# A change to a kernel

A Trainium2 kernel in raw Bass. Each change is traced through the code before it is run; then its result is given, and at the end why.

## The inputs

From the reference program:

~~~python
D_MODEL = 1024
BATCH = 1
SEQ = 512
DEPTH = 2
CHUNK = 64
N_MIXERS = 2
GLA_HEADS = 4
GLA_DK = D_MODEL // 2
GLA_DV = D_MODEL
GLA_DK_HEAD = GLA_DK // GLA_HEADS
GLA_DV_HEAD = GLA_DV // GLA_HEADS
GLA_GATE_RANK = 16
GLA_GATE_TAU = 16.0
GLA_IN_WIDTH = 2 * GLA_DK + 2 * GLA_DV + GLA_GATE_RANK
ATT_HEADS = 16
ATT_HEAD_DIM = D_MODEL // ATT_HEADS
LEFT_CHUNKS = 8
BAND = (LEFT_CHUNKS + 1) * CHUNK
MAX_REL = 128
N_REL = 2 * MAX_REL + 1
D_FF = 4 * D_MODEL
DEEPNORM_ALPHA = (2.0 * DEPTH) ** 0.25
DEEPNORM_BETA = (8.0 * DEPTH) ** -0.25
LN_EPS = 1e-5
RMS_EPS = 1e-6
NEG_INF = -1e30
N_GLA_LAYERS = (DEPTH + 1) // 2
N_ATT_LAYERS = DEPTH // 2
HGRN_HEADS = 4
HGRN_KEY = 128
HGRN_VAL = 128
HGRN_KW = HGRN_HEADS * HGRN_KEY
HGRN_VW = HGRN_HEADS * HGRN_VAL
HGRN_CHUNK = 64
POOL_WINDOWS = (2, 4, 8, 16)
POOL_GROUP = 128
POOL_WIDTH = POOL_GROUP * len(POOL_WINDOWS)
FOX_HEADS = 16
FOX_HEAD_DIM = 64
FOX_WIDTH = FOX_HEADS * FOX_HEAD_DIM
FOX_BLOCK = 128
N_ODD = DEPTH // 2
def setup_inputs(seed=0):
    out = dict(first_inputs(seed))
    for name, value in second_inputs(seed + 1).items():
        if name != "x":
            out[name + "_2"] = value
    return out
def setup_inputs(seed=0):
    import zlib
    import numpy as np
    out = dict(_drawn_inputs(seed))
    spreads = {}
    factors = {'gla_b_gk': 6.422,
     'gla_g_norm': 8.0,
     'att_b_in': 7.44,
     'att_rel_bias': 7.17,
     'norm_g_2': 2.943,
     'ada_b_2': 2.992,
     'hgrn_lb_2': 7.488,
     'hgrn_onorm_g_2': 7.82,
     'pool_scale_2': 8.0,
     'fox_qnorm_g_2': 8.0,
     'fox_knorm_g_2': 8.0}
    for name, (base, spread) in spreads.items():
        noise = np.random.default_rng([zlib.crc32(name.encode()), seed]).standard_normal(out[name].shape)
        drawn = base * np.exp(spread * noise) if base else spread * noise
        out[name] = __import__('jax').numpy.asarray(drawn.astype(out[name].dtype))
    for name, factor in factors.items():
        out[name] = (out[name] * factor).astype(out[name].dtype)
    return out
~~~

## The kernel

This version passes the check below. Parts that the changes do not touch are left out, as marked.

~~~python
from contextlib import ExitStack
import concourse.bass as bass
from concourse import mybir
F32 = mybir.dt.float32
F32R = mybir.dt.float32r
U32 = mybir.dt.uint32
ALU = mybir.AluOpType
ACT = mybir.ActivationFunctionType
AX = mybir.AxisListType.X
P = 128
SEQ = 512
D = 1024
ST = SEQ // P
KT = D // P
COLS = 512
HK = 4
# ... lines 17 to 34 left out
for _name, _rows in [("b_ada", DEPTH * 48), ("ln_g", 32), ("ln_b", 32), ("gla_b_gk", 4), ("gla_g_norm", 8),
# ... lines 36 to 40 left out
def build(nc, T, out):
# ... lines 42 to 46 left out
    with ctx:
        banks = ctx.enter_context(nc.psum_tensor("bank", [P, 8, COLS], F32))
        bank = [banks[:, i, :] for i in range(8)]
# ... lines 50 to 56 left out
        tok = sb("tok", [P, ST, D])
# ... lines 58 to 84 left out
        gate1 = sb("gate1", [P, D], where=first)
        gate2 = sb("gate2", [P, D], where=first)
        vec_ld = sem("vec_ld")
        def col(name, k=0, n=1):
            return cols[:, ROWS[name] + k:ROWS[name] + k + n]
        base, J = {}, 0
        PANELS = [("gla_in", 6), ("gla_out", 2), ("ff0", None), ("att_in", 6), ("att_out", 2), ("ff1", None),
# ... lines 92 to 97 left out
        W = {"gla_in": kview(T["gla_w_in"][0]), "gla_out": kview(T["gla_w_out"][0]),
             "att_in": kview(T["att_w_in"][0]), "att_out": kview(T["att_w_out"][0]),
# ... lines 100 to 108 left out
        w_used = sem("w_used")
        dve_step = sem("dve_step")
# ... lines 111 to 115 left out
        TS = {}
        for n, _ in PANELS:
            if n in ("att_out", "odd_out"):
                continue
            s = {"in": "in_", "out": "mid_"}.get(n.split("_")[-1], "hid_") + n
            TS[s] = {"k0": KT * len(TS), "tok_ready": sem("tok_ready_" + s), "bank_free": sem("bank_free_" + s), **shared}
        tile_done, tile0, var_made, sd_made = sem("tile_done"), {}, sem("var_made"), sem("sd_made")
        PHASE0 = {"att_in": 3, "odd_in": 5}
        tiles = 0
        for n, c in PANELS:
            if c:
                tile0[n] = tiles
                tiles += 3 * PHASE0[n] + 10 if n in PHASE0 else 3 * c
        norm0 = {n: ST * i for i, n in enumerate(("gla_out", "ff0", "att_out", "ff1"))}
# ... lines 130 to 141 left out
        def sp_column_half(sp, name, half, at):
            j = base[name] + 2 * PHASE0[name] + half
# ... lines 144 to 171 left out
        def first_half(pe, j, kind, free, free_at, ts, before={}):
            for k, t in WAVE:
                if (k, t) in before:
                    before[k, t]()
                if t == 0:
                    low_ready(pe, j, k)
                    pe.wait_ge(ts["bank_free"], k + 1)
                if k == 0:
                    pe.wait_ge(free, free_at + t + 1)
                mm = pe_tile(pe, bank[t][:, :], 0, k, k, t, kind, k == 0, False,
                             (ts["xT_ready"], ts["k0"] + k + 1) if t == 0 else None)
# ... lines 183 to 194 left out
        def pe_panel(pe, j, bk, kind, free, free_at, ts, first, last, between=None):
            if first:
                first_half(pe, j, kind, free, free_at, ts, {(3, 2): between} if between else {})
            for t, h in LAST_FIRST if last else [(t, h) for h in range(1 if first else 0, 2) for t in range(ST)]:
                if h == 0:
                    pe.wait_ge(free, free_at + t + 1)
                for k in range(HK):
                    if t == 0:
                        low_ready(pe, j + h, k)
                        if first:
                            pe.wait_ge(ts["xT_ready"], ts["k0"] + HK + k + 1)
# ... lines 206 to 210 left out
        def pe_panels(pe, name, ts, runs, between=None):
            s = TS[ts]
            i0 = 0
            for kind, pairs in runs:
                def pair(i):
                    for b in range(2):
                        pe_panel(pe, base[name] + 4 * i + 2 * b, 4 * b, kind[b], s["bank_free"], 8 * i + 4 * b, s,
                                 b == 0 and isinstance(i, int), b == 1 and kind == "NN", between)
# ... lines 219 to 229 left out
        def act_evac(act, name, ts, i, fn):
            for b in range(2):
                act_ahead(act, name, 2 * i + b, 0)
                for t in range(4):
                    if t == 3 and b == 0:
                        act_ahead(act, name, 2 * i, 1)
                    wait_tile(act, name, 2 * i + b, t)
                    fn(b, t, bank[4 * b + t]).then_inc(TS[ts]["bank_free"], 1)
            act_ahead(act, name, 2 * i + 1, 1)
        def pe_turn_x(pe, k):
            for t in range(ST):
                mm = pe.transpose(bank[k][:, t * P:t * P + P], x[:, t, k * P:k * P + P], ident[:, :])
            mm.then_inc(TS["in_gla_in"]["tr_done"], 1)
        def pe_second_columns(pe):
            pe.wait_ge(ada0_used, 2 * KT)
            pe.wait_ge(lohi_made, 1)
            pe_modcols(pe, acc0, [b + HK for b in FIRST_COLS], KT - 1, mod_done)
        def pe_transposes_gla(pe):
            s = TS["mid_gla_out"]
            for k in range(KT):
                pe.wait_ge(s["tok_ready"], 1 + k // HK)
                if k == 0:
                    pe.wait_ge(mod_made, 4)
                elif k in (2, 3):
                    pe.wait_ge(g_sem["g"], ST + k + 1)
                for t in range(ST):
                    mm = pe.transpose(bank[k][:, t * P:t * P + P], gg[:, t, k * P:k * P + P], ident[:, :])
                mm.then_inc(s["tr_done"], 1)
        def pe_transposes_hgrn(pe, ks):
            s = TS["mid_even_out"]
            for k in ks:
                if k in (0, 3, KT - 1):
                    pe.wait_ge(s["tok_ready"], {0: 1, 3: 2, KT - 1: 3}[k])
                elif k == 2:
                    pe.wait_ge(h_sem["pc"], 4)
                at = k * P - 3 * P if 3 <= k < KT - 1 else COLS + min(k, 3) * P
# ... lines 266 to 279 stand in the diff
            for k in range(KT):
                if k == min(ahead, HK) and between:
# ... lines 282 to 288 stand in the diff
            s = TS[ts]
            for k in range(KT):
                if k == HK and at_half:
                    at_half()
                act.wait_ge(s["tr_done"], s["k0"] + k + 1)
                if ts == "in_gla_in" and k == 0:
                    act.wait_ge(lohi_made, 1)
                elif ts == "in_gla_in" and k == HK:
                    act.wait_ge(mod_made, 1)
                elif ts == "hid_ff1" and k == 0:
                    act.wait_ge(mod_made, 7)
                if k >= 2:
                    act.wait_ge(s["xT_ready"], s["k0"] + k - 1)
                kw = {}
                if scale is not None:
                    kw["scale"] = scale(k)
                if bias is not None:
                    kw["bias"] = bias(k)
                act.activation(u32[:, k % 2], bank[k][:, :], ACT.Identity, **kw).then_inc(s["u_made"], 1)
                act.activation(xT[:, 0, k], bank[k][:, :], ACT.Identity, **kw).then_inc(s["bank_free"], 1)
        def dve_split_x(dve, ts, k):
            s = TS[ts]
            dve.wait_ge(s["u_made"], s["k0"] + k + 1)
            dve.wait_ge(s["bank_free"], k + 1)
            dve.tensor_tensor(xT[:, 1, k], u32[:, k % 2], xT[:, 0, k].bitcast(F32), ALU.subtract)\
               .then_inc(s["xT_ready"], 1)
        def dve_transposed(dve, ts, at_half=None):
            for k in range(KT):
                if k == HK and at_half:
                    at_half()
                dve_split_x(dve, ts, k)
# ... lines 320 to 372 left out
        def pe_ff(pe, l):
            s = FS[f"ff{l}"]
            b = base[f"ff{l}"]
            ts = TS[f"hid_ff{l}"]
            def up(m, peel=False):
                j = b if peel else b + 4 * m - 2
                if peel:
                    first_half(pe, j, "T", ts["bank_free"], 0, ts)
                for h in range(1 if peel else 0, 2):
                    for t in range(4):
                        if h == 0:
                            pe.wait_ge(s["sq_done"], 4 * m - 4 + t + 1)
                        for k in range(HK):
                            if t == 0:
                                low_ready(pe, j + h, k)
                            if peel and t == 0:
                                pe.wait_ge(ts["xT_ready"], ts["k0"] + HK * h + k + 1)
# ... lines 390 to 394 left out
            def down_tile(h, j, slot, t, bk, start=True, stop=True, columns=()):
                for k in range(HK):
                    if t == 0:
                        low_ready(pe, j, k)
                    for q, (a, c) in enumerate(PASSES):
                        n = 3 * k + q
                        if n < len(columns):
                            pe_modcols(pe, modacc[l], columns[n:n + 1], ST, mod_done if columns[n] == 15 else None)
# ... lines 403 to 414 left out
            def down_pair():
# ... lines 416 to 427 left out
                for t in range(ST):
                    for q, h in enumerate((hT[l], xT)):
                        columns = ()
                        if t == 0:
# ... lines 432 to 434 left out
                            columns = (range(12), range(12, 16))[q]
                        mm = down_tile(h, j + 2 + q, q, t, t, q == 0, q == 1, columns)
# ... lines 437 to 448 left out
            pe.wait_ge(mod_made, (5, 8)[l])
            for r, off in enumerate(mod_rows[l]):
                pe.wait_ge(s["acc_done"], 8 * (FB - 2) + 2 * r + 2)
                pe_modrow(pe, modacc[l], off, ST + 2 * r, mod_done)
            pe.wait_ge(s["acc_done"], 8 * (FB - 2) + 2 * ST)
            if l:
                pe_modcols(pe, modacc[l], range(24, 40), HK - 1, mod_done, at=SEQ - P)
# ... lines 456 to 494 left out
        def dve_ff(dve, l, cb, layers, gate, ln_at, before_pair, affine):
# ... lines 496 to 498 left out
            def square(m, ts=range(4)):
                for t in ts:
                    dve.wait_ge(s["relu_done"], 4 * m + t + 1)
                    dve.tensor_tensor(h32[l][:, t], bank[t][:, :], h32[l][:, t], ALU.mult).then_inc(s["sq_done"], 1)
            def residual(t, done):
                dve.tensor_tensor(tok[:, t], tok[:, t], lnrow[l][:, 0:1], ALU.mult).then_inc(res_done, 1)
                dve.wait_ge(res_done, 2 * ST * l + done + 1)
                dve.tensor_tensor(tok[:, t], tok[:, t], lnrow[l][:, 1:2], ALU.add).then_inc(res_done, 1)
# ... lines 507 to 525 left out
            def settle(n, t):
                c = slice(n * COLS, n * COLS + COLS)
                dchain(dve, dve.tensor_tensor(x[:, t, c], x[:, t, c], gate[:, c], ALU.mult))
                dchain(dve, dve.scalar_tensor_tensor(tok[:, t, c], tok[:, t, c], ALPHA, x[:, t, c], ALU.mult, ALU.add))
            def add_pair(n, t, settled=False):
# ... lines 531 to 537 left out
                if settled:
                    dve.tensor_tensor(z, y, gate[:, c], ALU.mult).then_inc(s["acc_done"], 1)
                    dve.wait_ge(s["acc_done"], 8 * (FB - 2) + m + 1)
                    dchain(dve, dve.tensor_tensor(tok[:, t, c], tok[:, t, c], z, ALU.add))
                else:
# ... lines 543 to 545 left out
                    dchain(dve, dve.scalar_tensor_tensor(tok[:, t, c], tok[:, t, c], ALPHA, z, ALU.mult, ALU.add))
                dve_statistics(dve, t, n)
            def ada(m, ks):
                acc = modacc[l][:, :].rearrange("p (l n) -> p l n", l=layers)[:, :, bass.ds(m * w, w)]
# ... lines 550 to 595 left out
        def pe_modcols(pe, acc, blocks, bk, done, wrap=6 * KT, at=0):
            for b in blocks:
                a = b % wrap * P
                mm = pe.matmul(bank[bk][:, at + b:at + b + 1], acc[:, a:a + P], ones[:, 0:1], start=True, stop=True)
            if done:
                mm.then_inc(done, 1)
# ... lines 602 to 615 left out
        def act_normalised(act, name, t, ready):
            act.wait_ge(var_made, norm0[name] + t + 1)
            achain(act, act_inverse_root(act, rstd[:, t:t + 1], mv[:, t, 1:2], sd[:, t:t + 1], 1.0, LN_EPS))
            achain(act, act.activation(shift[:, t:t + 1], negmean[:, t:t + 1], ACT.Identity, scale=rstd[:, t:t + 1]))
            for c in halves_of_last(t):
                act.activation(tok[:, t, c], tok[:, t, c], ACT.Identity, scale=rstd[:, t:t + 1], bias=shift[:, t:t + 1]).then_inc(ready, 1)
# ... lines 622 to 626 left out
        def dve_mix(dve, t, n, y, gate):
            c = slice(n * COLS, n * COLS + COLS)
            z = tok[:, t, c]
# ... lines 630 to 632 left out
        def dve_statistics(dve, t, n):
            dchain(dve, dve.bn_stats(stats[:, t, n], tok[:, t, n * COLS:n * COLS + COLS]))
            if n == 1:
                dchain(dve, dve.bn_aggr(mv[:, t], stats[:, t]))
                dve.tensor_scalar(negmean[:, t:t + 1], mv[:, t, 0:1], -1.0, None, ALU.mult).then_inc(var_made, 1)
        def dve_fold(dve, l, i, sh, sc):
            g, b = col("ln_g", (2 * l + i) * 8, 8), col("ln_b", (2 * l + i) * 8, 8)
# ... lines 640 to 643 left out
        def act_root(act, name, t):
            act.wait_ge(var_made, norm0[name] + t + 1)
            act_inverse_root(act, rstd[:, t:t + 1], mv[:, t, 1:2], sd[:, t:t + 1], 1.0, LN_EPS).then_inc(normed, 1)
        def act_rms(act, name, t):
# ... lines 648 to 650 left out
            for c in halves_of_last(t):
                act.activation(tok[:, t, c], x[:, t, c], ACT.Copy, scale=rms[:, t:t + 1]).then_inc(TS["in_" + name]["tok_ready"], 1)
# ... lines 653 to 661 left out
        def dve_residual(dve, l, tiles):
            for t in tiles:
                dchain(dve, dve.tensor_tensor(x[:, t], tok[:, t], lnrow[l][:, 0], ALU.mult))
# ... lines 665 to 671 left out
        ada_ring, modacc, hT, h32, htmp, lnrow, brow = {}, {}, {}, {}, {}, {}, {}
# ... lines 673 to 682 left out
        acc0 = tok[:, :, :].rearrange("p s d -> p (s d)")
# ... lines 684 to 701 left out
        for l in range(DEPTH):
            f_ctx = ExitStack()
            modacc[l] = sb(f"modacc{l}", [P, 6 * D], where=f_ctx)
# ... lines 705 to 713 left out
        aP = sb("aP", [P, 3, 2, SEQ], where=t_ctx)
# ... lines 715 to 719 left out
        aqr = sb("aqr", [P, 2, 2, SEQ], F32R, where=t_ctx)
        akr = sb("akr", [P, 2, 2, SEQ], F32R, where=t_ctx)
        aPT = sb("aPT", [P, 2, 2, SEQ], where=t_ctx)
# ... lines 723 to 727 left out
        o_hi["att_out"] = sb("att_o_hi", [P, KT, SEQ], F32R, where=t_ctx)
        o_lo["att_out"] = sb("att_o_lo", [P, KT, SEQ], F32R, where=t_ctx)
# ... lines 730 to 757 left out
        fcum, ft = gate1[0:HEADS, 0:SEQ], gate1[0:HEADS, SEQ:2 * SEQ]
# ... lines 759 to 788 left out
        mod_done, mod_made, lohi_made, gkT_done = sem("mod_done"), sem("mod_made"), sem("lohi_made"), sem("gkT_done")
# ... lines 790 to 813 left out
        def gla_pe(pe):
            s = g_sem
            free = TS["in_gla_in"]["bank_free"]
# ... lines 817 to 896 left out
            ts = TS["in_gla_in"]
            first_half(pe, base["gla_in"], "T", free, 0, ts,
                       {(1, 0): second_x, (2, 0): lambda: pe_turn_x(pe, KT - 2), (3, 1): lambda: pe_second_columns(pe)})
            pe.wait_ge(mod_made, 1)
            pe_turn_x(pe, KT - 1)
            for k in range(HK):
                low_ready(pe, base["gla_in"] + 1, k)
                pe.wait_ge(ts["xT_ready"], ts["k0"] + HK + k + 1)
# ... lines 905 to 915 left out
            for i in range(4 * 8):
# ... lines 917 to 932 left out
                if i == 22:
                    pe.wait_ge(ada0_used, 4 * KT)
                    pe.wait_ge(s["at"], GLA_H)
                    pe_modrow(pe, acc0, 2 * D, GLA_S, mod_done)
                if i == 23:
                    pe.wait_ge(ada0_used, 8 * KT)
                    pe.wait_ge(mod_made, 2)
                for b in COLUMNS_AT.get(i, ()):
                    mm = pe.matmul(bank[GLA_S][:, b:b + 1], acc0[:, b % (ST * KT) * P:b % (ST * KT) * P + P], ones[:, 0:1], start=True, stop=True)
                    if b == 39:
                        mm.then_inc(mod_done, 1)
                if i == 30:
                    pe.wait_ge(ada0_used, N0)
                    pe.wait_ge(mod_made, 3)
                    pe_modrow(pe, acc0, D, GLA_S, mod_done)
        def gla_act(act):
            s = g_sem
            free = TS["in_gla_in"]["bank_free"]
# ... lines 951 to 967 left out
            def softplus(h):
# ... lines 969 to 972 left out
                achain(act, act.activation(t, gla_pre(h), ACT.Abs, bias=col("gla_b_gk", h)))
# ... lines 974 to 1021 left out
        def gla_dve(dve, modulation):
# ... lines 1023 to 1027 left out
            def gates(h):
# ... lines 1029 to 1032 left out
                dchain(dve, dve.tensor_scalar(c, gla_pre(h), col("gla_b_gk", h), 0.0, ALU.add, ALU.min))
# ... lines 1034 to 1093 left out
            def row(r, gate_row):
                if r == 0:
                    dve.wait_ge(gate_ld, 32)
                dve.wait_ge(mod_done, 2 + 2 * r)
                dve_modrow(dve, gate_row, GLA_S)
                dve.sem_inc(mod_made, 1)
# ... lines 1100 to 1104 left out
            for i in range(4 * 8):
                if i == 29:
                    dve.wait_ge(mod_done, 3)
                    dve.tensor_tensor(modcol[:, 24:40], bank[GLA_S][:, 24:40], col("b_ada", 24, 16), ALU.add).then_inc(mod_made, 1)
# ... lines 1109 to 1133 left out
                if i == 22:
                    row(0, gate1)
# ... lines 1136 to 1150 left out
        D_BANK, O_BANK = 6, 7
        x_bank = lambda u: 2 * ((u + 1) % 3)
        PASSES = ((0, 0), (0, 1), (1, 0))
        both = {n: sem("att_" + n) for n in ("s", "mx", "ex", "nm", "tr", "pt", "pv", "hi", "ol", "split")}
        bt_ld = [sem("bt_ld0"), sem("bt_ld1")]
        ct_ld = [sem("ct_ld0"), sem("ct_ld1")]
        a_sem = {"u0": 0, **both}
        f_sem = {n: sem("fox_" + n) for n in ("normed", "sq", "ms", "ln", "rs", "fl", "z", "sp", "la", "cum", "lohi", "bf", "oh", "cw")}
        f_sem.update(both, u0=NU)
# ... lines 1160 to 1170 left out
        TWO, THREE, FOUR = (4,), (3, 6), (2, 4, 6)
        def turned_tiles(p, *cuts):
            return [("T", (p, i), c) for i, c in enumerate(cuts)]
        VALUES = [("N", t, ()) for t in range(ST)]
        ATT_IN = in_slots([turned_tiles(4, THREE, TWO), turned_tiles(5, THREE, TWO), VALUES,
# ... lines 1176 to 1180 left out
        def wait_slot_tile(eng, name, piece):
            half, last, done = piece[0], piece[7], piece[8]
            if last:
                eng.wait_ge(w_used, base[name] + 2 * PHASE0[name] + half + 1)
            else:
                eng.wait_ge(tile_done, tile0[name] + 3 * PHASE0[name] + done)
        def pe_slot_piece(pe, name, ts, piece, first_free):
            half, i, number, kind, _, k0, k1, last, _ = piece
            if k0 == 0:
                pe.wait_ge(TS[ts]["bank_free"], KT + ST * PHASE0[name] + number if number else first_free)
            for k in range(k0, k1):
                if i == 0 and k % 2 == 0:
                    low_ready(pe, base[name] + 2 * PHASE0[name] + half, k // 2)
                for n, (a, b) in enumerate(PASSES):
                    start, stop = k == 0 and n == 0, k == KT - 1 and n == 2
                    w = by_columns(wsp[:, half % 2, b])[:, k]
                    if kind == "T":
                        mm = pe.matmul(bank[D_BANK][:, :], w[:, i * P:i * P + P], xT[:, a, k, :], start=start, stop=stop)
                    else:
                        mm = pe.matmul(bank[D_BANK][:, 0:COLS // 2], xT[:, a, k, i * P:i * P + P], w, start=start, stop=stop)
# ... lines 1201 to 1203 left out
        def pe_piece(pe, name, ts, seq, bk, kind, h, t, free, free_at, order=range(ST)):
            s = TS[ts]
            if h == 0:
                pe.wait_ge(free, free_at + order[t] + 1)
            for k in range(HK):
                if t == 0:
                    low_ready(pe, base[name] + 2 * seq + h, k)
                if seq == 0 and t == 0:
                    pe.wait_ge(s["xT_ready"], s["k0"] + HK * h + k + 1)
                mm = pe_tile(pe, bank[bk + order[t]][:, :], h, k, HK * h + k, t, kind, h == 0 and k == 0, h == 1 and k == HK - 1)
            if t == 3:
                mm.then_inc(w_used, 1)
            elif h == 1:
                mm.then_inc(tile_done, 1)
        def pe_out_piece(pe, s, name, n, t, h):
            j = base[name] + 2 * n
            for k in range(HK):
                kk = HK * h + k
                if t == 0:
                    low_ready(pe, j + h, k)
                    if n == 0:
                        pe.wait_ge(s["ol"], s["u0"] // ST + kk + 1)
                for q, (a, b) in enumerate(PASSES):
                    mm = pe.matmul(bank[4 * n + t][:, :], (o_hi, o_lo)[a][name][:, kk, t * P:t * P + P], wsp[:, h, b, k, :],
                                   start=(kk == 0 and q == 0), stop=(kk == KT - 1 and q == 2))
            if t == 3:
                mm.then_inc(w_used, 1)
            elif h == 1:
                mm.then_inc(tile_done, 1)
        EARLY_OUT = {NU - 1: 0, NU: 1}
# ... lines 1234 to 1241 stand in the diff
            dchain(dve, dve.tensor_copy(hi, src))
            dve.tensor_tensor(lo, src, hi.bitcast(F32), ALU.subtract).then_inc(done, 1)
        def dve_split_of(dve, s, ring, src, p):
# ... lines 1245 to 1251 stand in the diff
                n = qt * P + P
                if qt == 0:
                    pe.wait_ge(s["split"], u0 // 2 + 2 * p + 2)
                if u == 1:
                    pe.wait_ge(TS[ts]["bank_free"], KT + ST * PHASE0[name])
                if u >= 3:
                    pe.wait_ge(s["pt"], u0 + u - 2)
                for i, (a, b) in enumerate(PASSES):
                    for j in range(2):
                        r = slice(j * HD, j * HD + HD)
                        mm = pe.matmul(bank[x_bank(u) + j][:, 0:n], qr[r, p % 2, a, qt * P:qt * P + P], kr[r, p % 2, b, 0:n],
                                       start=(i == 0), stop=(i == 2 and not mask), skip_group_check=True)
                if mask:
                    for i in range(2):
                        for j in range(2):
                            r = slice(j * HD, j * HD + HD)
                            mm = pe.matmul(bank[x_bank(u) + j][:, n - P:n], mask[0][r, i, :], mask[1][r, i, :], start=False, stop=(i == 1),
                                           skip_group_check=True)
                mm.then_inc(s["s"], 1)
            v_made = KT + ST * (PHASE0[name] - 1)
            if name == "odd_in":
                pe.wait_ge(TS[ts]["bank_free"], v_made + 2)
            scores(0)
            for u in range(NU + 2):
                if u in work:
# ... lines 1277 to 1285 stand in the diff
                    for j in range(2):
                        for kt in range(UNITS[w][1] + 1):
                            c = slice(kt * P, kt * P + P)
                            mm = pe.transpose(bank[x_bank(w) + j][:, c], pr[:, w % 3, j, c], ident[:, :])
                    mm.then_inc(s["tr"], 1)
                if u in work and u + 1 < NU:
                    scores(u + 1)
                if u >= 2:
                    w = u - 2
                    p, qt = UNITS[w]
                    pe.wait_ge(s["pt"], u0 + w + 1)
                    if qt == 0 and p:
                        pe.wait_ge(*o_read(p - 1))
                    if p >= PAIRS // 2:
                        pe.wait_ge(TS[ts]["bank_free"], v_free(name, p, qt))
                    for kt in range(qt + 1):
                        for j in range(2):
                            mm = pe.matmul(bank[O_BANK][j * HD:j * HD + HD, qt * P:qt * P + P],
                                           v[:, kt, (2 * p + j) * HD:(2 * p + j) * HD + HD], pt[:, w % 2, j, kt * P:kt * P + P],
                                           start=(kt == 0), stop=(kt == qt), skip_group_check=True)
                    mm.then_inc(s["pv"], 1)
                if u in EARLY_OUT:
                    pe_out_piece(pe, s, out_name, 0, EARLY_OUT[u], 0)
        def v_free(name, p, qt):
            before = 4 if p < 6 else {"att_in": 12, "odd_in": 10}[name]
            return KT + ST * PHASE0[name] + before + qt + 1
        def act_pairs(act, s, name, ts, work, pr, pt, mx, sm, evac, load, out_high, high_at):
            u0 = s["u0"]
            for u in range(NU + 4):
                if u >= 6 and u % ST == high_at:
                    out_high(u // ST - 1)
                if u < NU:
                    n = UNITS[u][1] * P + P
                    for j in range(2):
                        act.wait_ge(s["mx"], 2 * (u0 + u) + j + 1)
                        act.activation(pr[:, u % 3, j, 0:n], pr[:, u % 3, j, 0:n], ACT.Exp, scale=-1.0,
# ... lines 1322 to 1325 left out
                if u in work and work[u][6] == KT:
                    half, _, _, kind, at, _, _, last, _ = work[u]
                    wait_slot_tile(act, name, work[u])
                    evac(half, kind, at)
                    if last:
                        act_high(act, base[name] // 2 + PHASE0[name] + half // 2 + 1, half % 2)
                if 1 <= u <= NU:
# ... lines 1333 to 1337 left out
                    act.activation(pt[:, w % 2, :, 0:n], banks[:, x_bank(w):x_bank(w) + 2, 0:n], ACT.Copy).then_inc(s["pt"], 1)
        def dve_pairs(dve, s, bias, pr, mx, sm, rec, split_q, split_k, ready, extra):
            u0 = s["u0"]
            ready(0)
            for u in range(NU + 4):
                if u < NU:
                    p, qt = UNITS[u]
                    n = qt * P + P
                    dve.wait_ge(s["s"], u0 + u + 1)
                    if u >= 3:
                        dve.wait_ge(s["tr"], u0 + u - 2)
                    for j in range(2):
                        dve.tensor_tensor_reduce(pr[:, u % 3, j, 0:n], bank[x_bank(u) + j][:, 0:n], bias(p, j, n), -1.0, 3.0e38,
                                                 ALU.add, ALU.min, mx[:, 2 * u + j:2 * u + j + 1]).then_inc(s["mx"], 1)
                if 1 <= u <= NU:
                    w = u - 1
                    n = UNITS[w][1] * P + P
                    dve.wait_ge(s["ex"], 2 * (u0 + w + 1))
                    dchain(dve, dve.reciprocal(rec[:, 2 * w:2 * w + 2], sm[:, 2 * w:2 * w + 2]))
                    for j in range(2):
                        dve.tensor_scalar(pr[:, w % 3, j, 0:n], pr[:, w % 3, j, 0:n], rec[:, 2 * w + j:2 * w + j + 1], None, ALU.mult)\
                           .then_inc(s["nm"], 1)
                extra(u)
                if u < NU and u // ST + 1 < PAIRS:
                    p = u // ST + 1
                    if u % ST == 0:
                        split_q(p)
                    elif u % ST == 1:
                        split_k(p)
                    elif u % ST == 3:
                        ready(p)
        def att_bias_load(act, p):
            act.dma_start(abt[:, p % 2], T["rel_rows"][2 * p:2 * p + 2].rearrange("h q n -> q h n")).then_inc(bt_ld[p % 2], 16)
        def att_pe(pe):
            free = TS["in_att_in"]["bank_free"]
            first_half(pe, base["att_in"], "T", free, 0, TS["in_att_in"])
# ... lines 1374 to 1381 stand in the diff
                att_bias_load(act, p)
            def query(p, ps):
                return act.activation(aq[:, p], ps, ACT.Identity, scale=HD ** -0.5, bias=bq8[:, p:p + 1])
            def key(p, ps):
                return act.activation(ak[:, p], ps, ACT.Identity, bias=col("att_b_in", KT + p))
            for seq in range(3):
                act_ahead(act, "att_in", seq, 0)
                if seq == 2:
                    act.wait_ge(x_new, 2)
                for t in range(ST):
                    if t == 3 and seq < 2:
                        act_ahead(act, "att_in", seq, 1)
                    wait_tile(act, "att_in", seq, t)
                    if seq == 0:
                        query(t, bank[t][:, :]).then_inc(free, 1)
                    elif seq == 1:
                        key(t, bank[4 + t][:, :]).then_inc(free, 1)
                    else:
                        act.activation(tok[:, t, 0:COLS], bank[4 + V_BANK[t]][:, :], ACT.Copy).then_inc(free, 1)
            act_ahead(act, "att_in", 2, 1)
            def evac(half, kind, at):
                if kind == "T":
                    p, i = at
                    (query, key)[i](p, bank[D_BANK][:, :]).then_inc(free, 1)
                else:
                    c = COLS if half == 2 else COLS + COLS // 2
                    act.activation(tok[:, at, c:c + COLS // 2], bank[D_BANK][:, 0:COLS // 2], ACT.Copy).then_inc(free, 1)
            def out_high(p):
                act.wait_ge(a_sem["pv"], ST * p + ST)
                act.activation(o_hi["att_out"][:, p], bank[O_BANK][:, :], ACT.Identity, bias=col("att_b_in", 2 * KT + p))\
                   .then_inc(a_sem["hi"], 1)
            act_pairs(act, a_sem, "att_in", "in_att_in", ATT_IN, aP, aPT, a_max, a_sum, evac, att_bias_load, out_high, 2)
        def att_dve(dve):
            free = TS["in_att_in"]["bank_free"]
            tile_of = {4: (0, 1), 5: (2, 3), 6: (8, 9), 7: (10, 11)}
            def split_q(p):
                dve.wait_ge(free, KT + p + 1 if p < ST else KT + 3 * ST + tile_of[p][0] + 1)
                dve_split_of(dve, a_sem, aqr, aq, p)
            def split_k(p):
                dve.wait_ge(free, KT + ST + p + 1 if p < ST else KT + 3 * ST + tile_of[p][1] + 1)
                dve_split_of(dve, a_sem, akr, ak, p)
# ... lines 1423 to 1427 left out
            def extra(u):
                if u >= 6 and u % ST == 2:
                    p = u // ST - 1
                    dve.wait_ge(a_sem["hi"], p + 1)
                    dve.scalar_tensor_tensor(o_lo["att_out"][:, p], bank[O_BANK][:, :], col("att_b_in", 2 * KT + p),
                                             o_hi["att_out"][:, p].bitcast(F32), ALU.add, ALU.subtract).then_inc(a_sem["ol"], 1)
            split_q(0)
            split_k(0)
            dve_pairs(dve, a_sem, bias, aP, a_max, a_sum, a_rec, split_q, split_k, ready, extra)
        def fox_pe(pe):
            s = f_sem
            free = TS["in_odd_in"]["bank_free"]
# ... lines 1440 to 1464 left out
            pe_pairs(pe, s, "odd_in", "odd_out", "in_odd_in", ODD_IN, fqr, fkr, tok, fP, fPT, (eyer, cmaskr), lambda p: (s["oh"], p + 1))
        def fox_tile(i):
            return (fq, fk)[i // ST % 2][:, i // KT * ST + i % ST]
        def fox_act(act):
            s = f_sem
            free = TS["in_odd_in"]["bank_free"]
            def copied(seq, t):
                wait_tile(act, "odd_in", seq, t)
                src = bank[seq % 2 * 4 + t][:, :]
                dst = tok[:, t, 0:COLS] if seq == 4 else fox_tile(ST * seq + t)
# ... lines 1475 to 1526 left out
            def evac(half, kind, at):
                if kind == "N":
                    c = COLS if half == 2 else COLS + COLS // 2
                    act.activation(tok[:, at, c:c + COLS // 2], bank[D_BANK][:, 0:COLS // 2], ACT.Copy).then_inc(free, 1)
                else:
                    p = sum(at)
                    if p >= ST:
                        act.wait_ge(s["ol"], PAIRS + p - ST + 1)
                    act.activation(gT[:, p % ST], bank[D_BANK][:, :], ACT.Tanh, scale=0.5).then_inc(s["z"], 1)
# ... lines 1536 to 1539 left out
        def fox_dve(dve):
            s = f_sem
            free = TS["in_odd_in"]["bank_free"]
# ... lines 1543 to 1546 left out
            dchain(dve, dve.tensor_scalar(qg8[:, :], col("fox_qnorm_g_2"), HD ** -0.5, None, ALU.mult))
# ... lines 1548 to 1565 left out
            for i in range(2 * KT):
                g = (qg8[:, 0:1], col("fox_knorm_g_2"))[i // ST % 2]
# ... lines 1568 to 1579 left out
            def extra(u):
                if u in ODD_IN and ODD_IN[u][3] == "T" and ODD_IN[u][6] == KT:
                    p = sum(ODD_IN[u][4])
                    dve.wait_ge(s["z"], p + 2)
                    dve.scalar_tensor_tensor(gT[:, p % ST], gT[:, p % ST], 1.0, bank[D_BANK][:, :], ALU.add, ALU.mult)\
# ... lines 1585 to 1591 left out
                if u >= 7 and u % ST == 3:
                    p = u // ST - 1
                    dve.wait_ge(s["hi"], PAIRS + p + 1)
                    dve.tensor_tensor(o_lo["odd_out"][:, p], gT[:, p % ST], o_hi["odd_out"][:, p].bitcast(F32), ALU.subtract)\
                       .then_inc(s["ol"], 1)
# ... lines 1597 to 1621 left out
        def hgrn_pe(pe):
            s = h_sem
            free = TS["in_even_in"]["bank_free"]
# ... lines 1625 to 1725 left out
        def hgrn_act(act):
            s = h_sem
            free = TS["in_even_in"]["bank_free"]
            def evac(i):
# ... lines 1730 to 1737 left out
                sg = tok[:, t, COLS:D] if seq == 3 else hu[:, t]
# ... lines 1739 to 1761 left out
            def pool_copy(g):
                act.wait_ge(s["po"], g + 1)
                act.activation(tok[:, :, g * P:g * P + P], bank[KE_BANK][:, :].rearrange("p (t c) -> p t c", t=ST),
# ... lines 1765 to 1790 left out
            act_transposed(act, "mid_even_out", lambda k: col("pool_scale_2", k - 3) if 3 <= k < KT - 1 else
                           col("hgrn_onorm_g_2", min(k, 3)), None, last_head)
        def hgrn_dve_bounds(dve):
            s = h_sem
            r = [col("hgrn_lb_2", 4 * i, 4) for i in range(3)]
# ... lines 1796 to 1806 left out
        def hgrn_dve(dve):
# ... lines 1808 to 1813 left out
            for h in range(4):
                dve.wait_ge(TS["in_even_in"]["bank_free"], KT + ST + h + 1)
# ... lines 1816 to 1869 left out
            def written(h):
# ... lines 1871 to 1873 left out
                for c in range(ST):
                    t = tok[:, c, COLS + h * P:COLS + h * P + P]
                    dve.scalar_tensor_tensor(t, bank[HO_BANK][:, c * P:c * P + P], hrs[:, h, c:c + 1], t, ALU.mult, ALU.mult)\
                       .then_inc(s["out"], 1)
            def gate(n):
                t = n % ST
                sg = tok[:, t, COLS:D] if n < ST else hu[:, t]
                dve.wait_ge(s["sg"], n + 1)
                dve.tensor_tensor(sg, sg, bank[HD_BANK + t % 2][:, :], ALU.mult).then_inc(s["g"], 1)
            def pool(g):
                u, w, o = hu[:, g], POOLS[g], pools[:, g % 2]
                dve.wait_ge(TS["in_even_in"]["bank_free"], KT + 3 * ST + g + 1)
# ... lines 1886 to 1893 left out
            def pool_gated(t):
                dve.wait_ge(s["pc"], 4)
                dve.wait_ge(s["g"], ST + t + 1)
                y = tok[:, t, 0:COLS]
# ... lines 1898 to 1939 left out
        def _(sp):
# ... lines 1941 to 1961 left out
            for r, (gate, piece) in enumerate([(gate1, 2), (gate2, 5)]):
                sp.dma_start(gate[:, :], T["b_ada"][0, piece * D:piece * D + D].partition_broadcast(P)).then_inc(gate_ld, 16)
# ... lines 1964 to 1981 left out
            sp_ff(sp, 0, ADA[1].unsqueeze(2), [T["b_ada"][1, i * D:i * D + D] for i in (2, 5)])
            sp.wait_ge(x_new, 1)
            sp_lnrow(sp, 0, 1)
            sp_panels(sp, "att_in", PHASE0["att_in"])
            for half in range(6):
                sp_column_half(sp, "att_in", half, PHASE0["att_in"] * COLS + half * (COLS // 2))
            sp_panels(sp, "att_out", 2)
            sp.wait_ge(a_sem["ol"], PAIRS)
# ... lines 1990 to 2062 left out
        def _(act):
# ... lines 2064 to 2067 left out
            act.activation(ctmp[:, :], col("c", 0, 16), ACT.Exp, scale=-1.0).then_inc(esil_done, 1)
# ... lines 2069 to 2074 left out
            act_transposed(act, "mid_gla_out", lambda k: col("gla_g_norm", k), None)
# ... lines 2076 to 2079 left out
            act_normalised_tiles(act, "ff0", TS["in_att_in"]["tok_ready"], base["att_in"] // 2)
            act_transposed(act, "in_att_in", scale_at, bias_at, lambda: act_high(act, base["att_in"] // 2, 1))
            att_act(act)
            act_out(act, "att_out")
            act_normalised_tiles(act, "att_out", TS["hid_ff1"]["tok_ready"], base["att_out"] // 2 + 2)
            act_transposed(act, "hid_ff1", scale_at, bias_at, lambda: act_high(act, base["ff1"] // 2, 1))
# ... lines 2086 to 2100 left out
            hgrn_act(act)
            act_out(act, "even_out")
            for t in range(ST):
                if t == ST - 1:
                    act_high(act, base["odd_in"] // 2, 0)
                act_rms(act, "odd_in", t)
            act_transposed(act, "in_odd_in", scale_at, bias_at, lambda: act_high(act, base["odd_in"] // 2, 1))
            fox_act(act)
            act_out(act, "odd_out")
        @block.tensor
        def _(pe):
            pe.wait_ge(vec_ld, 16)
            pe.wait_ge(const_made, 3)
            for t in range(NV):
                mm = pe.transpose(bank[0][:, t * P:t * P + P], vrow[:, t, :], ident[:, :])
            mm.then_inc(vtr_done, 1)
            pe.wait_ge(x_ld, 16)
            pe.wait_ge(cols_made, 1)
            pe.wait_ge(ada0_used, 4)
            for k in range(HK):
                pe_turn_x(pe, k)
            pe.wait_ge(ada0_used, KT)
            pe_modcols(pe, acc0, FIRST_COLS, KT - 1, vtr_done)
            gla_pe(pe)
            pe_transposes_gla(pe)
            pe_panels(pe, "gla_out", "mid_gla_out", [("NN", 1)])
            pe_transposes_by_tile(pe, "hid_ff0", 2, KT - 1)
            pe_ff(pe, 0)
            pe.wait_ge(const_made, NCONST)
# ... lines 2130 to 2136 stand in the diff
            hgrn_pe(pe)
            pe_transposes_hgrn(pe, range(KT - 1))
            pe_panels(pe, "even_out", "mid_even_out", [("NN", 1)], lambda: pe_transposes_hgrn(pe, [KT - 1]))
            pe_transposes_by_tile(pe, "in_odd_in", 1, KT - 1)
            fox_pe(pe)
            pe_out(pe, f_sem, "odd_out")
        @block.vector
        def _(dve):
            dve.wait_ge(esil_done, 1)
            dchain(dve, dve.tensor_scalar(ctmp[:, :], ctmp[:, :], 1.0, None, ALU.add))
            dchain(dve, dve.reciprocal(ctmp[:, :], ctmp[:, :]))
            dchain(dve, dve.tensor_tensor(csil[:, :], ctmp[:, :], col("c", 0, 16), ALU.mult))
            def first_tile(g):
                part, k = g // KT, g % KT
                i = [k in ks for ks in FIRST_LOADS].index(True)
                dve_mod_tile(dve, by_two(acc0[:, 0:2 * D])[:, :, part * COLS:part * COLS + COLS], ring_s[:, k], k,
                             csil[:, k:k + 1], ada0_ld[i], 16 * (part + 1) * len(FIRST_LOADS[i]), ada0_used, g)
            def first_sums(part, sem, n, made):
                dve.wait_ge(sem, n)
                sums, c = bank[KT - 1], HK * part
                dchain(dve, dve.tensor_tensor(bcol[:, c:c + HK], sums[:, c:c + HK], col("b_ada", c, HK), ALU.add))
                dchain(dve, dve.tensor_tensor(ctmp[:, 0:HK], sums[:, KT + c:KT + c + HK], col("b_ada", KT + c, HK), ALU.add))
                dchain(dve, dve.tensor_tensor(scol[:, c:c + HK], ctmp[:, 0:HK], ones[:, c:c + HK], ALU.add))
                dve.sem_inc(made, 1)
            for g in range(KT):
                first_tile(g)
            first_sums(0, vtr_done, 2, lohi_made)
            for k in range(HK):
                first_tile(KT + k)
# ... lines 2166 to 2168 left out
            first_sums(1, mod_done, 1, mod_made)
# ... lines 2170 to 2182 left out
            def y_and_statistics(name, gate):
                for n in range(2):
                    for t in range(ST):
                        wait_tile(dve, name, n, t)
                        dve_mix(dve, t, n, bank[4 * n + t][:, :], gate)
            def next_columns(at, bk, bias, done, off=0):
                c = slice(at, at + 16)
                dve.wait_ge(mod_done, done)
                dchain(dve, dve.tensor_tensor(modcol[:, c], bank[bk][:, off + at:off + at + 16], bias, ALU.add))
            def next_rows(l, one, done):
                dve.wait_ge(brow_ld, 32 * l + 32)
                for r, gate in enumerate((gate1, gate2)):
                    dve.wait_ge(mod_done, done + r)
                    for n in range(2):
                        c = slice(n * COLS, n * COLS + COLS)
                        dchain(dve, dve.scalar_tensor_tensor(gate[:, c], bank[4 + 2 * r + n][:, :], one, brow[l][:, r, c], ALU.add, ALU.add))
                dve.sem_inc(mod_made, 1)
            def rms_fold(l):
                dchain(dve, dve.tensor_scalar(ctmp[:, 0:8], modcol[:, 24 * l + 8:24 * l + 16], 1.0, None, ALU.add))
                dchain(dve, dve.tensor_tensor(scol[:, :], col("norm_g_2", KT * l, KT), ctmp[:, 0:8], ALU.mult))
                dchain(dve, dve.tensor_copy(bcol[:, :], modcol[:, 24 * l:24 * l + 8]))
            ready = TS["hid_ff0"]["tok_ready"]
            dve_fold(dve, 0, 0, 24, 32)
            dve.sem_inc(ready, 1)
            y_and_statistics("gla_out", gate1)
            dve.wait_ge(ready, ST + 2)
            dve_transposed(dve, "hid_ff0")
            dchain(dve, dve.tensor_scalar(bq8[:, :], col("att_b_in", 0, KT), HD ** -0.5, None, ALU.mult))
            ready = TS["in_att_in"]["tok_ready"]
            def before_pair0():
                next_columns(0, ST, col("b_ada", 48, 16), 5)
                dve_fold(dve, 0, 1, 0, 8)
                dve.sem_inc(mod_made, 1)
            dve_ff(dve, 0, 0, 1, gate2, 32, before_pair0, None)
            next_rows(0, 1.0, 6)
            dve_transposed(dve, "in_att_in")
            dve.wait_ge(ln_ld, 64)
# ... lines 2220 to 2229 stand in the diff
                next_columns(0, ST, col("ada_b_2", 0, 16), 9)
                rms_fold(0)
                dve.sem_inc(mod_made, 1)
                dve.wait_ge(ln_ld, 128)
            def affine1(t):
                dchain(dve, dve.scalar_tensor_tensor(tok[:, t], tok[:, t], mv[:, t, 0:1], lnrow[1][:, 0], ALU.subtract, ALU.mult))
                dve.wait_ge(normed, t + 1)
                dve.scalar_tensor_tensor(x[:, t], tok[:, t], rstd[:, t:t + 1], lnrow[1][:, 1], ALU.mult, ALU.add)\
                   .then_inc(RS["even_in"]["x"], 1)
            dve_ff(dve, 1, KT, DEPTH, gate2, 96, before_pair1, affine1)
            next_columns(24, HK - 1, col("ada_b_2", 24, 16), 12, SEQ - P)
            next_rows(1, 0.0, 10)
            dve.sem_inc(x_new, 1)
            dve_transposed(dve, "in_even_in")
            hgrn_dve(dve)
            rms_fold(1)
            def gated(name, gate, new, halves):
                for n in range(2):
                    for t in range(ST):
                        c = slice(n * COLS, n * COLS + COLS)
                        wait_tile(dve, name, n, t)
                        dchain(dve, dve.tensor_tensor(tok[:, t, c], bank[4 * n + t][:, :], gate[:, c], ALU.mult))
                        ins = dve.tensor_tensor(x[:, t, c], x[:, t, c], tok[:, t, c], ALU.add)
                        if n == 1 or halves:
                            ins.then_inc(new, 1)
            gated("even_out", gate1, RS["odd_in"]["x"], False)
            dve.sem_inc(x_new, 1)
            dve_transposed(dve, "in_odd_in")
            dve.wait_ge(w16_ld, 32)
# ... lines 2259 to 2262 left out
_NAMES = ["x", "c", "w_ada", "b_ada", "ln_g", "ln_b", "gla_w_in", "gla_w_gk2", "gla_b_gk", "gla_g_norm", "gla_w_out",
# ... lines 2264 to 2295 left out
~~~

## The check

Each version is built for the chip and then run in the instruction-level simulator with its race detector on. The run must end, and the outputs must be finite and agree with the reference within bounds. A version can fail by a data race, a semaphore race, a deadlock, NaN or inf, wrong values, a read of memory that it has not written, or a refusal by the build. The simulator fills memory that was never written with NaN and refuses most reads of bytes that still belong to an earlier tile.

## Change 1, to the kernel above

~~~diff
--- before.py
+++ after.py
@@ -266,14 +266,15 @@
                 for t in range(ST):
                     mm = pe.transpose(bank[k][:, t * P:t * P + P], tok[:, t, at:at + P], ident[:, :])
                 mm.then_inc(s["tr_done"], 1)
-        def pe_transposes_by_tile(pe, ts, need, ahead, between=None):
+        def pe_transposes_by_tile(pe, ts, need, ahead, between=None, late=None):
             s = TS[ts]
             def turn(k, t):
                 return pe.transpose(bank[k][:, t * P:t * P + P], tok[:, t, k * P:k * P + P], ident[:, :])
             for t in range(ST - 1):
                 pe.wait_ge(s["tok_ready"], need + t)
                 for k in range(min(HK, ahead)):
-                    turn(k, t)
+                    if k != late:
+                        turn(k, t)
             for k in range(HK, ahead):
                 for t in range(ST - 1):
                     turn(k, t)
@@ -282,7 +283,9 @@
                     between()
                 if k % HK == 0:
                     pe.wait_ge(s["tok_ready"], need + ST - 1 + k // HK)
-                for t in range(ST - 1 if k >= ahead else 0):
+                if k == late:
+                    pe.wait_ge(mod_made, 7)
+                for t in range(ST - 1 if k >= ahead or k == late else 0):
                     turn(k, t)
                 turn(k, ST - 1).then_inc(s["tr_done"], 1)
         def act_transposed(act, ts, scale, bias, at_half=None):
@@ -1234,8 +1237,6 @@
         def pe_out(pe, s, name):
             for t, h in [(t, h) for h in range(2) for t in range(ST)][len(EARLY_OUT):]:
                 pe_out_piece(pe, s, name, 0, t, h)
-            if name == "att_out":
-                pe.wait_ge(mod_made, 7)
             for t, h in LAST_FIRST:
                 pe_out_piece(pe, s, name, 1, t, h)
         def dve_split(dve, hi, lo, src, done):
@@ -1245,7 +1246,7 @@
             if p >= 2:
                 dve.wait_ge(s["s"], s["u0"] + ST * (p - 1))
             dve_split(dve, ring[:, p % 2, 0], ring[:, p % 2, 1], src[:, p], s["split"])
-        def pe_pairs(pe, s, name, out_name, ts, work, qr, kr, v, pr, pt, mask, o_read, columns={}):
+        def pe_pairs(pe, s, name, out_name, ts, work, qr, kr, v, pr, pt, mask, o_read):
             u0 = s["u0"]
             def scores(u):
                 p, qt = UNITS[u]
@@ -1277,9 +1278,6 @@
                     pe_slot_piece(pe, name, ts, work[u], v_made + (1 if name == "att_in" else 2))
                 if u not in work and u + 1 < NU:
                     scores(u + 1)
-                if u in columns:
-                    pe.wait_ge(TS[ts]["bank_free"], KT + ST * PHASE0[name] + 4 * ST)
-                    pe_modcols(pe, modacc[0], columns[u], D_BANK, mod_done if columns[u][-1] == 39 else None)
                 if 1 <= u <= NU:
                     w = u - 1
                     pe.wait_ge(s["nm"], 2 * (u0 + w + 1))
@@ -1374,8 +1372,7 @@
             for seq, bk, kind, free_at in ((0, 0, "T", 0), (1, 4, "T", ST), (2, 4, "N", KT + ST)):
                 for i in range(0 if seq else ST, 2 * ST):
                     pe_piece(pe, "att_in", "in_att_in", seq, bk, kind, i // ST, i % ST, free, free_at, range(ST) if seq < 2 else V_BANK)
-            pe_pairs(pe, a_sem, "att_in", "att_out", "in_att_in", ATT_IN, aqr, akr, tok, aP, aPT, None, lambda p: (a_sem["ol"], p + 1),
-                     {27: range(24, 32), 28: range(32, 40)})
+            pe_pairs(pe, a_sem, "att_in", "att_out", "in_att_in", ATT_IN, aqr, akr, tok, aP, aPT, None, lambda p: (a_sem["ol"], p + 1))
         def att_act(act):
             free = TS["in_att_in"]["bank_free"]
             for p in range(2):
@@ -2130,7 +2127,8 @@
             pe_transposes_by_tile(pe, "in_att_in", 1, HK, lambda: pe.wait_ge(mod_made, 6))
             att_pe(pe)
             pe_out(pe, a_sem, "att_out")
-            pe_transposes_by_tile(pe, "hid_ff1", 1, KT - 1)
+            pe_modcols(pe, modacc[0], range(24, 40), HK - 1, mod_done)
+            pe_transposes_by_tile(pe, "hid_ff1", 1, KT - 1, late=HK - 1)
             pe_ff(pe, 1)
             pe_transposes_by_tile(pe, "in_even_in", 1, HK - 1, lambda: pe.wait_ge(mod_made, 9))
             pe_panels(pe, "even_in", "in_even_in", [("TT", 1)])
@@ -2220,10 +2218,10 @@
             dve_residual(dve, 0, range(ST))
             att_dve(dve)
             ready = TS["hid_ff1"]["tok_ready"]
-            next_columns(24, D_BANK, col("b_ada", 72, 16), 8)
+            y_and_statistics("att_out", gate1)
+            next_columns(24, HK - 1, col("b_ada", 72, 16), 8)
             dve_fold(dve, 1, 0, 24, 32)
             dve.sem_inc(mod_made, 1)
-            y_and_statistics("att_out", gate1)
             dve.wait_ge(ready, ST + 1)
             dve_transposed(dve, "hid_ff1")
             def before_pair1():
~~~

### Trace

1. The diff, hunk by hunk.
   - `pe_transposes_by_tile` gains `late`. Block `k == late` skips the early turns and does all four `turn(k, t)` after `pe.wait_ge(mod_made, 7)`. It touches `bank[k]`, `tok`, `tr_done`.
   - `pe_out` loses `pe.wait_ge(mod_made, 7)` between its n = 0 and n = 1 halves.
   - `pe_pairs` loses `columns`, with its `bank_free` wait and the two `pe_modcols` into `D_BANK` (6) at u = 27 and 28.
   - `att_pe` drops the matching argument.
   - The tensor block adds `pe_modcols(pe, modacc[0], range(24, 40), HK - 1, mod_done)` after `pe_out`, into bank 3, and passes `late=HK - 1`.
   - The vector block puts `y_and_statistics("att_out", gate1)` before `next_columns(24, HK - 1, ..., 8)`, `dve_fold` and the `mod_made` increment.

2. `late=3`, `ahead=7`, `need=1`. For t = 0, 1, 2 the early loop turns k = 0, 1, 2 after `tok_ready` 1, 2, 3. The second loop turns k = 4, 5, 6 for t = 0..2. In the third loop k = 0 waits `tok_ready` 4, then k = 0, 1, 2 each turn t = 3. At k = 3 the PE waits `mod_made` 7 and turns t = 0..3. At k = 4 it waits `tok_ready` 5; k = 7 turns all four. Every block gets four turns and one `tr_done`. Other calls have `late=None`, so `k != late` is always true and `k == late` never, and they are unchanged.

3. Does the late wait form a cycle? `mod_made` 7 comes from the DVE after `y_and_statistics` and `next_columns`, which waits `mod_done` 8. The new `pe_modcols` raises that before any transpose on the same queue. `y_and_statistics` needs only the PE's att_out tiles, issued earlier. ACT waits `tr_done` for k = 0 and then `mod_made` 7; that does not hold up the DVE, whose later `ready` wait of ST + 1 = 5 counts ACT's normalised tiles, the last in two halves, which do not need `mod_made` 7. No cycle.

4. Do the counts still fit? The old code incremented `mod_done` once, at the columns ending in 39; the new call increments once, through `done`. The DVE still waits 8 and later 9, 10, 11 and 12. `mod_made` still gets one increment here, before the `before_pair1` one that `pe_ff(pe, 1)` waits for as 8. The counts agree.

5. Operand check: the new matmuls have `acc[:, a:a + P]` as stationary operand and `ones[:, 0:1]` as moving operand, with output `bank[3][:, 24:25]` up to `bank[3][:, 39:40]`. `next_columns` with `off=0` reads `bank[3][:, 24:40]`, the same sixteen columns. Shape and address agree. `modacc[0]` is read later than before; the printed DVE order puts `dve_ff(dve, 1, ...)` after the `mod_done` 8 wait. Most of the allocation lines are left out, so nothing more is claimed about that buffer's bytes.

6. What did bank 3 hold just before the new matmuls? `pe_out_piece` writes `bank[4 * n + t]`. With n = 0, t = 3 that is bank 3, all 512 columns, the output projection of token tile 3, first column half. It is closed at h = 1, k = 3 with `mm.then_inc(w_used, 1)`. With n = 1 the banks are 4 to 7, so nothing in the second half of `pe_out` touches bank 3.

7. Who reads that tile? `y_and_statistics` runs n = 0, t = 0..3 and then n = 1. At n = 0, t = 3 it does `wait_tile(dve, name, 0, 3)` and `dve_mix(dve, t, n, bank[4 * n + t][:, :], gate)`, whose `y` is `bank[3][:, :]`. The wait orders the DVE read after the PE's projection. The question is what orders this read before the next PE write to bank 3.

8. The PE queue after the last n = 0 piece: `pe_out_piece(..., 1, t, h)` for `LAST_FIRST`, then at once `pe_modcols`. `pe_modcols` contains no wait. In `pe_out_piece` with n = 1 the only call that may wait is `low_ready(pe, j + h, k)` at t == 0, for the weight panel; the `s["ol"]` wait is under `n == 0`. The body of `low_ready` is left out. By its use it concerns the weight panel, and no printed DVE line between `att_dve` and the n = 0 mixes produces anything for it. The removed `mod_made` 7 would not have covered it either: formerly the DVE raised it before `y_and_statistics`.

9. Could the later waits close it? The `tok_ready` wait does follow the DVE's reading of all n = 0 tiles: `act_normalised` waits `var_made`, which is incremented only in `dve_statistics` with n == 1. That is what protected banks 0 to 3 against the transposes. It stands after the new `pe_modcols`, inside `pe_transposes_by_tile`. Likewise `mod_made` 7 guards only the k = 3 transposes. Neither precedes the new write.

10. Running it: the DVE may still be at n = 0, t = 1 when the PE, having finished banks 4 to 7 without hearing from the DVE, writes columns 24 to 39 of bank 3. The read of y for tile 3 would then take modulation sums in sixteen columns. Even where the DVE is ahead in time, no semaphore passes from its bank 3 read to the PE's write. The Trainium skill's PSUM page says that a TensorE write and a VectorE read in the same bank and quadrant at once raise a collision, which the hardware does not arbitrate, and that software must guard by semaphore. All 128 partitions are written here, so all quadrants overlap.

11. The old place was different: D_BANK was entered after `bank_free` reached KT + ST * PHASE0 + 16, so ACT's evacuation of it was ordered. That wait went with the removed block, and no equivalent for bank 3 was added.

12. Weighing: the turn order, counts and the reverse direction (column read before the k = 3 transposes) hold. The unordered pair is the PE's column matmuls into bank 3 against the DVE's read of att_out tile n = 0, t = 3. It is missing on every schedule as an ordering, so the race detector should report it before any value comparison. Wrong values are possible only on some timings and rank lower. The forecast is a data race on PSUM bank 3.

Verdict before the run: it fails with a data race (chance of passing: 5 in 100).

### Result

The version failed with a data race.

~~~text
PsumBankConflict: PSUM bank conflict (core 0): PE WRITE(bank) and the earlier DVE READ(bank) both use PSUM bank 3, partitions 0-31, and nothing orders them: the earlier instruction is DVE instruction #796 and engine PE is only synchronized with DVE instructions through #786.
Prior Instruction I-12911 : DVE TensorTensor wait:S[w_used]>=62 out=[dt.float32@tok_set+3072:[[4096, 128], [1, 512]]] in=[dt.float32@bank_set+1536:[[4096, 128], [1, 512]], dt.float32@gate1_set:[[1024, 128], [1, 512]]] op=AluOpType.mult  update:S[dve_step]++1
Current Instruction I-6896 :  PE Matmult out=[dt.float32@bank_set+1560:[[4096, 128], [1, 1]]] in=[dt.float32@ones_set:[[128, 128], [1, 1]], dt.float32@modacc0_set+3072:[[6144, 128], [1, 128]]] start_tensor_calc=True stop_tensor_calc=True tile_size=(128, 128) tile_position=(0, 0) 
~~~

## Trying a fix

Steps 6 to 9 found it. DVE #796 is the mix reading `bank_set+1536`, tile n = 0, t = 3; the PE matmul at +1560 writes column 24 of bank 3 from `modacc0`, synchronized only through #786. A DVE-to-PE wait must precede `pe_modcols`.

~~~diff
--- before.py
+++ after.py
@@ -2128,4 +2128,5 @@
             att_pe(pe)
             pe_out(pe, a_sem, "att_out")
+            pe.wait_ge(TS["hid_ff1"]["tok_ready"], 1)
             pe_modcols(pe, modacc[0], range(24, 40), HK - 1, mod_done)
             pe_transposes_by_tile(pe, "hid_ff1", 1, KT - 1, late=HK - 1)
~~~

The first `tok_ready` follows `var_made` for tile 0 at n = 1, which the DVE raises after all n = 0 mixes, so its bank 3 read precedes the write. That path needs only att_out tiles already issued, and no `mod_made` 7, so no cycle appears; no count changes. The removed `bank_free` wait is still covered by `v_free` at the last unit. The remaining risk is the longer life of `modacc[0]`, whose neighbours in memory are not printed. Chance of passing: 87 in 100.

The patched version passed the check.

The run confirms that the wait orders the mix's read before the column matmuls; the patched version was not run on a chip. It cures the fault, though it orders more than the reported pair needs: `tok_ready` 1 also includes the DVE's n = 1 mix and statistics of tile 0 and ACT's first normalised tile, through `act_normalised_tiles`, whose body is left out. The first transpose on the same queue needs that count anyway, so only the column matmuls are held by the added wait. The pass does not prove separately that `modacc[0]` may live longer.

## Why change 1 failed

The rule, from the message, is that a PE write and an earlier DVE read of one PSUM bank and quadrant need an ordering between them. Before the change, the first PE writes to bank 3 after the mixes were the transposes, behind `tok_ready`, and the column matmuls went to `D_BANK` behind their own `bank_free` wait. A chip is exposed too: the Trainium skill's PSUM page says such overlap raises `PSUM_COLLISION` and damages the data read (not run).

The trace in hindsight. Steps 6 to 10 decided it and hold. The recount agrees: `tok_ready` 1 to 5 in step 2, `mod_done` 8 and `mod_made` 7 in steps 3 and 4, columns 24 to 39 in step 5.

Step 8 rested on the left-out body of `low_ready`, and step 7 on parts of `dve_mix` and `wait_tile`; the message settles both. The pass of the patched version bears out steps 2 to 5 in the simulator: the `late` turns, counts and waits caused no other failure there. No second fault was named.

To carry over. When scratch matmuls are moved into a PSUM bank that another engine uses, check that a wait standing before the first new matmul, not one a few instructions later on the same queue, follows that engine's last earlier access to the bank in the quadrants that the matmuls write.
